# A change to a kernel

A Trainium2 kernel in Tile. Each change is traced through the code before it is run; then its result is given, and at the end why.

## The inputs

From the reference program:

~~~python
D_MODEL = 1024
BATCH = 1
SEQ = 2048
DEPTH = 1
EPS = 1e-6
N_HEADS_ATT = 8
N_KV_HEADS = 2
HEAD_DIM_ATT = 64
GROUP_SIZE = N_HEADS_ATT // N_KV_HEADS
WINDOW = 128
BLOCK = 128
N_HEADS_M = 4
HEAD_DIM_M = 128
CHUNK = 128
CONV_WIDTH = 3
ATT_Q = N_HEADS_ATT * HEAD_DIM_ATT
ATT_KV = N_KV_HEADS * HEAD_DIM_ATT
M_W = N_HEADS_M * HEAD_DIM_M
MIX_WIDTH = ATT_Q + M_W
N_GATES = 4 * N_HEADS_M
IN_SIZES = [ATT_Q, ATT_KV, ATT_KV, M_W, M_W, M_W, M_W, N_GATES]
IN_COLS = int(sum(IN_SIZES))
IN_SPLITS = [int(s) for s in np.cumsum(IN_SIZES)[:-1]]
D_FF = ((8 * D_MODEL // 3 + 255) // 256) * 256
N_MOD = 6
kernel_name = "hymba_style_attn_mlstm_encoder_layer"
_drawn_inputs = setup_inputs
def setup_inputs(seed: int = 0) -> dict:
    key = jax.random.key(seed)
    ks = jax.random.split(key, 20)
    nrm = lambda k, shape, scale: jax.random.normal(k, shape, jnp.float32) * scale
    gain = lambda k, shape: 1.0 + 0.02 * jax.random.normal(k, shape, jnp.float32)
    fb = jnp.linspace(3.0, 6.0, N_HEADS_M, dtype=jnp.float32)
    b_gates = jnp.concatenate([
        nrm(ks[8], (DEPTH, N_HEADS_M), 0.1),
        fb + nrm(ks[9], (DEPTH, N_HEADS_M), 0.1),
        nrm(ks[10], (DEPTH, N_HEADS_M), 0.1),
        fb + nrm(ks[11], (DEPTH, N_HEADS_M), 0.1),
    ], axis=-1)
    return {
        "x": nrm(ks[0], (BATCH, SEQ, D_MODEL), 1.0),
        "c": nrm(ks[1], (BATCH, D_MODEL), 1.0),
        "w_mod": nrm(ks[2], (DEPTH, D_MODEL, N_MOD * D_MODEL), D_MODEL ** -0.5),
        "b_mod": nrm(ks[3], (DEPTH, N_MOD * D_MODEL), 0.02),
        "g_norm1": gain(ks[4], (DEPTH, D_MODEL)),
        "w_in": nrm(ks[5], (DEPTH, D_MODEL, IN_COLS), D_MODEL ** -0.5),
        "conv_w": nrm(ks[6], (DEPTH, CONV_WIDTH, 2 * M_W), CONV_WIDTH ** -0.5),
        "conv_b": nrm(ks[7], (DEPTH, 2 * M_W), 0.02),
        "b_gates": b_gates,
        "sink": nrm(ks[12], (DEPTH, N_HEADS_ATT), 0.5),
        "g_attn_out": gain(ks[13], (DEPTH, ATT_Q)),
        "g_mlstm_out": gain(ks[14], (DEPTH, M_W)),
        "w_out": nrm(ks[15], (DEPTH, MIX_WIDTH, D_MODEL), MIX_WIDTH ** -0.5),
        "g_norm2": gain(ks[16], (DEPTH, D_MODEL)),
        "w_ffn_in": nrm(ks[17], (DEPTH, D_MODEL, 2 * D_FF), D_MODEL ** -0.5),
        "w_ffn_out": nrm(ks[18], (DEPTH, D_FF, D_MODEL), D_FF ** -0.5),
        "g_final": gain(ks[19], (D_MODEL,)),
    }
def setup_inputs(seed=0):
    import zlib
    import numpy as np
    out = dict(_drawn_inputs(seed))
    spreads = {}
    factors = {'g_norm1': 6.535,
     'conv_b': 200.0,
     'sink': 8.0,
     'g_attn_out': 63.798,
     'g_mlstm_out': 100.645,
     'g_norm2': 13.715,
     'g_final': 22.283}
    for name, (base, spread) in spreads.items():
        noise = np.random.default_rng([zlib.crc32(name.encode()), seed]).standard_normal(out[name].shape)
        drawn = base * np.exp(spread * noise) if base else spread * noise
        out[name] = __import__('jax').numpy.asarray(drawn.astype(out[name].dtype))
    for name, factor in factors.items():
        out[name] = (out[name] * factor).astype(out[name].dtype)
    return out
~~~

## The kernel

This version passes the check below. Parts that the changes do not touch are left out, as marked.

~~~python
import math
from collections import deque
from contextlib import ExitStack
from itertools import islice
import concourse.bass as bass
import concourse.tile as tile
from concourse import mybir
from concourse.masks import make_identity
from concourse._compat import with_exitstack
F32 = mybir.dt.float32
F32R = mybir.dt.float32r
BF16 = mybir.dt.bfloat16
I32 = mybir.dt.int32
AF = mybir.ActivationFunctionType
ALU = mybir.AluOpType
MUL, ADD, SUB, MAX, MIN = ALU.mult, ALU.add, ALU.subtract, ALU.max, ALU.min
PSUM = bass.MemoryType.PSUM
DRAM = bass.MemoryType.DRAM
P = 128
T = 2048
D = 1024
KT = D // P
NT = T // P
NB = T // 512
DFF = 2816
HA, KV, HD = 8, 2, 64
# ... lines 27 to 31 left out
def hybrid_layer_kernel(
    ctx: ExitStack, tc: tile.TileContext,
    x, c, w_mod, b_mod, g_norm1, w_in, conv_w, conv_b, b_gates, sink,
    g_attn_out, g_mlstm_out, w_out, g_norm2, w_ffn_in, w_ffn_out, g_final, out,
):
    nc = tc.nc
    pe, dve, act, pool, sp = nc.tensor, nc.vector, nc.scalar, nc.gpsimd, nc.sync
    x, out = x[0], out[0]
    w_mod, w_in, w_out = w_mod[0], w_in[0], w_out[0]
    w_ffn_in, w_ffn_out = w_ffn_in[0], w_ffn_out[0]
    cp = ctx.enter_context(tc.tile_pool(name="const", bufs=1))
    dp = ctx.enter_context(tc.tile_pool(name="dram", bufs=1, space=DRAM))
    pp = ctx.enter_context(tc.tile_pool(name="psum", bufs=2, space=PSUM))
    def bank(tag, name):
        return pp.tile([P, 512], F32, tag=tag, name=name, bufs={"g": 2, "a": 2, "b": 1, "c": 2, "d": 1}[tag])
    def mm3(o, lh, ll, rh, rl, first, last):
        pe.matmul(o, lh, rh, start=first, stop=False)
        pe.matmul(o, lh, rl, start=False, stop=False)
        pe.matmul(o, ll, rh, start=False, stop=last)
    vst_d = dp.tile([T, KV, 2, HD], F32, name="vst_d")
    vaug_d = dp.tile([T, HM, 129], F32, name="vaug_d")
    qk_d = dp.tile([2, HM, NB, P, 512], F32, name="qk_d")
    qst_d = dp.tile([HA, P, T], F32, name="qst_d")
    kst_d = dp.tile([KV, 2, P, T], F32, name="kst_d")
    mxa_d = dp.tile([NT, 512, P], F32, name="mxa_d")
    mxm_d = dp.tile([HM, NT, P, P], F32, name="mxm_d")
    og_d = dp.tile([NT, HM, P, P], F32, name="og_d")
    x1_d = dp.tile([T, D], F32, name="x1_d")
    st_d = dp.tile([2, P], F32, name="st_d")
# ... lines 61 to 66 stand in the diff
    dve.memset(ones_r.bitcast(F32), 1.0)
    ones = ones_r.bitcast(F32)
    cols = cp.tile([P, 112], F32, name="cols")
    sc_col = cp.tile([P, KT], F32, name="sc_col")
    mod = cp.tile([P, 6, KT], F32, name="mod")
    gs1 = cp.tile([P, KT], F32, name="gs1")
    gs2 = cp.tile([P, KT], F32, name="gs2")
    cvw = cp.tile([P, 3, KT], F32, name="cvw")
# ... lines 75 to 85 stand in the diff
        dve.tensor_scalar(hh, vv, -0.5, None, MUL)
        for _ in range(3):
            dve.tensor_tensor(a, y, y, MUL)
            dve.tensor_tensor(a, a, hh, MUL)
            dve.scalar_tensor_tensor(y, a, 1.5, y, ADD, MUL)
        return y
    fill = deque()
    def pull(n=1):
        while n > 0 and fill:
            if next(fill[0], None) is None:
                fill.popleft()
            else:
                n -= 1
    def finish_fill(g):
        while any(f is g for f in fill):
            pull()
    def split(src, hi, lo):
        act.activation(hi, src, AF.Copy)
        dve.tensor_tensor(lo, src, hi.bitcast(F32), SUB)
    xs, s2s = ExitStack(), ExitStack()
    hp = ctx.enter_context(tc.tile_pool(name="big", bufs=1, side="left"))
    def big(i, name, shape=(P, 2, 512), dt=F32R):
        return hp.tile(list(shape), dt, tag=f"big{i}", name=name)
    class Kt:
        def __init__(self, n, name):
            self.t = [[big(8 * n + 4 * z + i, name) for i in range(4)] for z in range(2)]
# ... lines 112 to 133 stand in the diff
    wm_slots = deque(range(8, 16))
    def load_mod(m, z):
        r = []
        for k in range(0, KT, 2):
            w = big(wm_slots[0], "wmod", (P, 2, 512), F32)
            wm_slots.rotate(-1)
            sp.dma_start(w, w_mod[k * P:(k + 2) * P, m * D + z * 512:m * D + (z + 1) * 512]
                         .rearrange("(k p) c -> p k c", p=P))
            r.append(w)
        return r
    def mod_sum(pl, m, z, ws_, n_pe):
        acc = pl.tile([P, 512], F32, tag="macc", name="macc")
        for k in range(n_pe, KT):
            w = ws_[k // 2][:, k % 2, :]
# ... lines 148 to 151 left out
        if n_pe:
            ps = bank("b", "modrow")
            for k in range(n_pe):
                pe.matmul(ps[:1, :], sc_col[:, k:k + 1], ws_[k // 2][:, k % 2, :], start=k == 0, stop=False)
            pe.matmul(ps[:1, :], ones[:, 0:1], acc, start=False, stop=True)
            row = pl.tile([1, 512], F32, tag="mrow", name="mrow", bufs=1)
            act.activation(row, ps[:1, :], AF.Copy)
            ps = bank("b", "modps")
            for k in range(4):
                pe.matmul(ps[:, k:k + 1], row[:, k * P:(k + 1) * P], ones[:1, 0:1], start=True, stop=True)
        else:
            ps = bank("d", "modps")
# ... lines 164 to 166 left out
    def mod_bias(m, z, ps):
        o = O_BM + m * KT + 4 * z
        dve.tensor_tensor(mod[:, m, 4 * z:4 * z + 4], ps[:, :4], cols[:, o:o + 4], ADD)
    wslots = deque()
    def load_w(src, shape, gate=None):
        pl, i = wslots[0]
        wslots.rotate(-1)
        r = pl.tile([P, D], F32, tag="wraw", name="wraw", bufs=1)
        hi = pl.tile([P, D], F32R, tag=f"w{i}h", name="whi", bufs=1)
        lo = pl.tile([P, D], F32R, tag=f"w{i}l", name="wlo", bufs=1)
        v = lambda t: t.rearrange("p (a b) -> p a b", a=shape[0])
        sp.dma_start(v(r), src)
        if gate is not None:
            pool.tensor_tensor(v(r), v(r), gate, MUL)
        act.activation(hi, r, AF.Copy)
        pool.tensor_tensor(lo, r, hi.bitcast(F32), SUB)
        return v(hi), v(lo)
# ... lines 184 to 193 stand in the diff
        rows = s1.tile([112, P], F32, name="rows", bufs=1)
        sp.dma_start(c8, c.rearrange("o (a b) -> (o a) b", b=P))
        wm = {(1, 0): load_mod(1, 0)}
        for src, o, n in ((c, O_C, 8), (g_norm1, O_G1, 8), (g_norm2, O_G2, 8), (conv_b, O_CB, 8),
                          (conv_w[0], O_CW, 24), (b_mod, O_BM, 48), (g_attn_out, O_GA, 4), (g_mlstm_out, O_GM, 4)):
            sp.dma_start(rows[o:o + n, :], src.rearrange("o (a b) -> (o a) b", b=P))
        ps = bank("a", "colps")
        pe.transpose(ps[:, :KT], c8, ident[:KT, :KT])
        cc8 = s1.tile([P, KT], F32, name="cc8", bufs=1)
        th = s1.tile([P, KT], F32, name="th", bufs=1)
        dve.tensor_copy(cc8, ps[:, :KT])
        act.activation(th, cc8, AF.Tanh, scale=0.5)
        dve.scalar_tensor_tensor(sc_col, th, 1.0, cc8, ADD, MUL)
        dve.tensor_scalar(sc_col, sc_col, 0.5, None, MUL)
        ps = bank("a", "colps")
        pe.transpose(ps[:, :112], rows, ident[:112, :112])
        dve.tensor_copy(cols, ps[:, :112])
        dve.tensor_scalar(cvw, cols[:, O_CW:O_CW + 24].rearrange("p (j k) -> p j k", j=3), 0.5, None, MUL)
        dve.tensor_scalar(cvb, cols[:, O_CB:O_CB + KT], 0.5, None, MUL)
# ... lines 213 to 218 left out
        bg = s1.tile([P, 16], F32, name="bg", bufs=1)
        sp.dma_start(bg, b_gates[0].partition_broadcast(P))
        def load_x(n):
            r = []
            for i in range(4):
                t = (big(20 + 4 * n + i, "xt", (P, D), F32) if n in (1, 2) else
                     s1.tile([P, D], F32, tag="x4", name="xt", bufs=4))
                sp.dma_start(t, x[(4 * n + i) * P:(4 * n + i + 1) * P, :])
                r.append(t)
            return r
        NA, NV = 272, 384
        wh = sw.tile([P, KT, NA + NV], F32R, name="wnh", bufs=1)
        wl = sw.tile([P, KT, NA + NV], F32R, name="wnl", bufs=1)
        BD = (slice(0, 4), slice(4, 8))
        def start_mod(z):
# ... lines 234 to 236 left out
            for m, n_pe in ((1, 0), (0, 4)):
                mod_sum(s1, m, z, wm[m, z], n_pe)
            dve.scalar_tensor_tensor(gs1[:, BD[z]], mod[:, 1, BD[z]], 1.0, cols[:, O_G1 + 4 * z:O_G1 + 4 * z + 4], ADD, MUL)
        def load_nat(z):
            w4 = w_in[z * 512:(z + 1) * 512].rearrange("(k p) c -> p k c", p=P)
            r = [big(16 + 4 * z, "wnr", (P, 4, 144), F32)] + [big(17 + 4 * z + i, "wnr", (P, 2, 512), F32) for i in range(2)]
# ... lines 243 to 247 left out
        def split_nat(z, r):
            ks = BD[z]
            act.activation(wh[:, ks, :144], r[0], AF.Copy)
            dve.tensor_tensor(wl[:, ks, :144], r[0], wh[:, ks, :144].bitcast(F32), SUB)
            for i in range(4):
                k, v = 4 * z + i, r[1 + i // 2][:, i % 2]
                act.activation(wh[:, k, 144:], v, AF.Copy)
                (pool, dve)[i % 2].tensor_tensor(wl[:, k, 144:], v, wh[:, k, 144:].bitcast(F32), SUB)
        def norm1(n, xt):
            hT.append(Kt(n, f"hT{n}"))
            return norm_block(s1, xt, gs1, mod[:, 0, :], hT[n])
        def nat_mm(n, i, pa, pv, ks):
            for o, cs in ((pa[:, :NA], slice(0, NA)), (pv[:, :NV], slice(NA, NA + NV))):
                for k in ks:
                    lh, ll = (hT[n](s, k, slice(i * P, (i + 1) * P)) for s in (0, 1))
                    mm3(o, lh, ll, wh[:, k, cs], wl[:, k, cs], k == 0, k == KT - 1)
        gn = cp.tile([P, 2, 2, HM, NT], F32, name="gn")
        bgv = bg.rearrange("p (d y h) -> p y d h", d=2, y=2)
        xts = [load_x(0)]
        start_mod(0)
# ... lines 268 to 274 stand in the diff
        start_mod(1)
        split_nat(1, wn[1])
        deque(g0, 0)
        xts += [load_x(1), load_x(2)]
        for n in range(NB):
            if n + 1 < NB:
                deque(norm1(n + 1, xts[n + 1] if n < 2 else load_x(3)), 0)
            else:
                xs.close()
                wp = ctx.enter_context(tc.tile_pool(name="w", bufs=1, side="left", reuse_waits="tile"))
                wslots.extend([(wp, 0), (wp, 1)])
                w_first = proj_cols(C_KM)
            for i in range(4):
                tt = 4 * n + i
                if n == 0 and i < 3:
                    pa, pv = ops[i]
                    nat_mm(n, i, pa, pv, range(4, KT))
                else:
                    pa, pv = bank("g", "pa"), bank("a", "pv")
                    nat_mm(n, i, pa, pv, range(KT))
                vs = sw.tile([P, KV, 2, HD], F32R, tag="vs", name="vs", bufs=1)
                va = sw.tile([P, HM, 129], F32, tag="va", name="va")
                pav = pa[:, :128].rearrange("p (k d) -> p k d", k=KV)
                act.activation(vs[:, :, 0, :], pav, AF.Copy)
                dve.tensor_tensor(vs[:, :, 1, :], pav, vs[:, :, 0, :].bitcast(F32), SUB)
                dve.tensor_tensor(gn[:, :, :, :, tt], pa[:, 128:144].rearrange("p (d y h) -> p y d h", d=2, y=2), bgv, ADD)
                act.activation(va[:, 0, :128], pa[:, 144:272], AF.Copy)
                act.activation(va[:, 1:, :128], pv[:, :384].rearrange("p (h d) -> p h d", d=128), AF.Copy)
                pool.memset(va[:, :, 128:129], 1.0)
# ... lines 304 to 309 stand in the diff
                pe.matmul(ps, w[i == 2][:, k, :], hT[n](i == 1, k), start=(k == 0 and i == 0),
                          stop=(k == KT - 1 and i == 2))
                yield True
    def conv_tile(j, h, w=None):
        w = w or proj_cols((C_QM, C_KM)[j] + h * P)
        kk = j * HM + h
        w0, w1, w2 = (cvw[:, i, kk:kk + 1] for i in range(3))
        edge = s2.tile([P, 2 * NB], F32, tag="edge", name="edge")
        prev = None
        def finish(a, n):
            t = s2.tile([P, 512], F32, tag="ctanh", name="ctanh")
            act.activation(t, a, AF.Tanh)
            dve.scalar_tensor_tensor(a, t, 1.0, a, ADD, MUL)
            sp.dma_start(qk_d[j, h, n], a)
        for n in range(NB):
            ps = bank("g", "gps")
            yield from proj_mm(ps, w, n)
            a = s2.tile([P, 512], F32, tag="cacc", name="cacc", bufs=3)
            act.activation(a, ps, AF.Identity, bias=cvb[:, kk:kk + 1], scale=w1)
            act.activation(edge[:, 2 * n:2 * n + 2], ps[:, 0:512:511], AF.Copy)
            dve.scalar_tensor_tensor(a[:, 1:], ps[:, :511], w0, a[:, 1:], MUL, ADD)
            dve.scalar_tensor_tensor(a[:, :511], ps[:, 1:], w2, a[:, :511], MUL, ADD)
            if prev is not None:
                dve.scalar_tensor_tensor(a[:, 0:1], edge[:, 2 * n - 1:2 * n], w0, a[:, 0:1], MUL, ADD)
                dve.scalar_tensor_tensor(prev[:, 511:512], edge[:, 2 * n:2 * n + 1], w2, prev[:, 511:512], MUL, ADD)
                finish(prev, n - 1)
            prev = a
        finish(prev, NB - 1)
    def qk_att(pl, tags, j):
        w = proj_cols(C_QA + j * P)
        for n in range(NB):
            ps = bank("g", "gps")
            yield from proj_mm(ps, w, n)
            ts = slice(n * 512, (n + 1) * 512)
            hi = pl.tile([P, 512], F32R, tag=tags[0][0], name="qhi", bufs=tags[0][1])
            lo = pl.tile([P, 512], F32R, tag=tags[1][0], name="qlo", bufs=tags[1][1])
            s = 0.125 if j < 4 else 1.0
            act.activation(hi, ps, AF.Copy, scale=s)
            dve.scalar_tensor_tensor(lo, ps, s, hi.bitcast(F32), MUL, SUB)
            for i in range(2):
                rs = slice(i * 64, (i + 1) * 64)
                if j < 4:
                    sp.dma_start(qst_d[2 * j + i, 0:64, ts], hi[rs].bitcast(F32))
                    sp.dma_start(qst_d[2 * j + i, 64:128, ts], lo[rs].bitcast(F32))
                else:
                    for z in range(2):
                        sp.dma_start(kst_d[i, 0, z * 64:(z + 1) * 64, ts], hi[rs].bitcast(F32))
                        sp.dma_start(kst_d[i, 1, z * 64:(z + 1) * 64, ts], lo[rs].bitcast(F32))
    def o_tiles(heads, blocks, ws_):
        if not ws_:
            ws_.extend(proj_cols(C_OM + h * P) for h in heads)
        for n in blocks:
            for h, w in zip(heads, ws_):
                ps = bank("g", "gps")
                yield from proj_mm(ps, w, n)
                t = wp.tile([P, 512], F32, tag="oth", name="oth")
                act.activation(t, ps, AF.Tanh, scale=0.5)
# ... lines 367 to 373 left out
    def mod_steps(m):
        for z in range(2):
            acc = s2.tile([P, 512], F32, tag="macc", name="macc", bufs=1)
            for k in range(KT):
                w = s2.tile([P, 512], F32, tag="wmod", name="wmod")
                sp.dma_start(w, w_mod[k * P:(k + 1) * P, m * D + z * 512:m * D + (z + 1) * 512])
# ... lines 380 to 383 left out
                if k < KT - 1:
                    yield True
            hi = s2.tile([P, 512], F32R, tag="macch", name="macch", bufs=1)
            lo = s2.tile([P, 512], F32R, tag="maccl", name="maccl", bufs=1)
            split(acc, hi, lo)
            later.append([4, lambda z=z, hi=hi, lo=lo: mod_row(m, z, hi, lo)])
            yield True
    def mod_row(m, z, hi, lo):
        ps = bank("a", "modrow")
        pe.matmul(ps, ones_r, hi, start=True, stop=False)
        pe.matmul(ps, ones_r, lo, start=False, stop=True)
        row = s2.tile([P, 512], F32, tag="macch", name="mrow", bufs=1)
        act.activation(row, ps, AF.Copy)
        for k in range(4):
            rk = row[:, k * P:(k + 1) * P]
            dve.tensor_tensor_reduce(out=rk, in0=rk, in1=ident, op0=MUL, op1=ADD, scale=1.0, scalar=0.0,
                                     accum_out=mod[:, m, 4 * z + k:4 * z + k + 1])
        if z:
            o = O_BM + m * KT
            dve.tensor_tensor(mod[:, m, :], mod[:, m, :], cols[:, o:o + KT], ADD)
    def mlstm(h, mods, nb, nf):
        DS = float(128 ** -0.5)
        row = lambda d, cc: d * 64 + h * NT + cc
        cb = s2.tile([P, NT, 129], F32, tag="cb", name="cb", bufs=1)
        eTv = eT.rearrange("p (d r) -> p d r", d=2)
        def load_v(n):
            va = s2.tile([P, 4, 129], F32, tag="mv", name="mv", bufs=2)
# ... lines 411 to 436 left out
        for cc in list(range(NT - 1, 0, -1)) + [0]:
# ... lines 438 to 441 left out
            new = None
            if cc:
                new = (cc, *k_chunk(blk[n][0][:, i * P:(i + 1) * P], blk[n][1][:, i, :], 1, cc))
# ... lines 445 to 482 left out
        def products(cc, sc, qs, va_c, kv, cf):
# ... lines 484 to 503 left out
            hst, ssq = out_[n]
# ... lines 505 to 512 left out
            jk = s2.tile([P, P], BF16, tag="mjk", name="mjk", bufs=1)
# ... lines 514 to 526 left out
        for cc in range(NT + 1):
            tick()
            next(mods, None)
            new = None
            if cc < NT:
                new = scores(cc)
# ... lines 533 to 536 left out
    def att_loads(bi, kv):
        k0, k1 = max(0, bi - 1), min(NT - 1, bi + 1)
        nk = k1 - k0 + 1
        ks = slice(k0 * P, (k1 + 1) * P)
# ... lines 541 to 547 left out
    class Unit:
# ... lines 549 to 573 left out
        def transpose(self, i):
            if i >= self.nk:
                return
            tp = bank("ccb"[i], "atp")
            for g in range(4):
                pe.transpose(tp[:, g * P:(g + 1) * P], self.p[g][:, i * P:(i + 1) * P], ident)
            hi = s3.tile([P, 512], F32R, tag="apth", name="apth", bufs=3)
            lo = s3.tile([P, 512], F32R, tag="aptl", name="aptl", bufs=3)
            split(tp, hi, lo)
            self.pt.append((hi, lo))
        def values(self, i):
# ... lines 585 to 588 left out
            hi, lo = self.pt[i]
# ... lines 590 to 592 left out
                t = s3.tile([64, 512], F32, tag="at", name="at")
# ... lines 594 to 597 left out
    ps = bank("c", "gps")
# ... lines 599 to 602 left out
    dve.memset(s2.tile([P, 512], F32, tag="ctanh", name="gt3")[:, 0:1], 0.0)
# ... lines 604 to 608 left out
    ig, fg = gt("ig"), gt("fg")
# ... lines 610 to 659 left out
    act.activation(it, ux, AF.Exp, bias=mc[:, 0:1], scale=-1.0)
    dve.tensor_scalar(it, it, float(128 ** -0.5), None, MUL)
    dve.tensor_tensor(em, b, ux, ADD)
    act.activation(em, em, AF.Exp, scale=-1.0)
    act.activation(wr, r, AF.Exp, bias=mc[:, 1:2])
# ... lines 665 to 668 left out
    def gates_end():
        ps = bank("c", "gps2")
        for j, s in enumerate((r, wr, em)):
            pe.transpose(ps[:, j * P:(j + 1) * P], s, ident)
        for j, o in enumerate((rT, wT, eT)):
# ... lines 674 to 677 left out
    for h in range(HM):
        fill.extend(convs[h])
# ... lines 680 to 682 left out
    first = [qk_att(s2, tags2, j) for j in (4, 0, 1)]
    fill.extend(first)
# ... lines 685 to 689 left out
    for _ in range(6):
# ... lines 691 to 694 left out
    assert not fill and not later
    dve.scalar_tensor_tensor(gs2, mod[:, 4, :], 1.0, cols[:, O_G2:O_G2 + KT], ADD, MUL)
    sp.dma_start(gate_d[0].rearrange("(k p) -> p k", p=P), mod[:, 2, :])
    sp.dma_start(gate_d[1].rearrange("(k p) -> p k", p=P), mod[:, 5, :])
    s2s.close()
    s3s, mxs = ExitStack(), ExitStack()
    s3 = s3s.enter_context(tc.tile_pool(name="s3", bufs=2, side="right", reuse_waits="tile"))
    bias = s3.tile([P, HA, 3 * P], BF16, name="abias", bufs=1)
    skb = s3.tile([P, HA], F32, name="skb", bufs=1)
    nsk = s3.tile([P, HA], F32, name="nsk", bufs=1)
    sp.dma_start(skb, sink[0].partition_broadcast(P))
# ... lines 706 to 712 left out
    for h in range(HA):
        dve.tensor_scalar(bias[:, h, :], d2, -(2.0 ** -(h + 1)), None, MUL)
    tags3 = (("qhi", 2), ("qlo", 2))
    second = [qk_att(s3, tags3, j) for j in (2, 3)]
    fill.extend(second)
    BO = tuple(reversed(range(NB)))
    TO = [4 * n + i for n in BO for i in range(4)]
    wo23 = []
    lasts = [o_tiles((2, 3), (n,), wo23) for n in BO]
    fill.extend([o_tiles((h,), range(NB), []) for h in (0, 1)] + lasts)
    order = [(bi, kv) for kv in range(KV) for bi in range(NT)]
    ahead = att_loads(*order[0])
    pull(44)
    u1 = u2 = None
    for s_ in range(len(order) + 2):
        if s_ + 1 == NT:
# ... lines 729 to 731 left out
        if s_ < len(order):
            u0 = Unit(*ahead)
            if s_ + 1 < len(order):
                ahead = att_loads(*order[s_ + 1])
        for g in range(4):
# ... lines 737 to 739 left out
            if u2 and g < 3:
                u2.values(g)
# ... lines 742 to 747 left out
            pull(2 if i < 2 else 1)
        u2, u1 = u1, u0
    s3s.close()
    xp = ctx.enter_context(tc.tile_pool(name="xp", bufs=2, side="left", reuse_waits="tile"))
    mx = mxs.enter_context(tc.tile_pool(name="mx", bufs=2, side="right", reuse_waits="tile"))
    def mix_load(tt):
        raw = mx.tile([P, KT, P], F32, tag="mraw", name="mraw")
        sp.dma_start(raw[:, 0:4, :], mxa_d[tt].rearrange("(k p) t -> p k t", p=P))
        sp.dma_start(raw[:, 4:8, :], mxm_d[:, tt].rearrange("h p t -> p h t"))
        og = mx.tile([P, 4, P], F32, tag="og", name="og", bufs=1)
        sp.dma_start(og, og_d[tt].rearrange("h p t -> p h t"))
        xr = mx.tile([P, D], F32, tag="xr", name="xr")
# ... lines 760 to 772 stand in the diff
        mh = mx.tile([P, KT, P], F32R, tag="mh", name="mh")
        ml = mx.tile([P, KT, P], F32R, tag="ml", name="ml")
        for ks in (slice(4, 8), slice(0, 4)):
            act.activation(mh[:, ks, :], raw[:, ks, :], AF.Copy)
# ... lines 777 to 783 stand in the diff
        js = slice(j * 512, (j + 1) * 512)
        wo.append(Kt(3 - j, f"wo{j}"))
        for k in range(0, KT, 2):
            r = xp.tile([P, 2, 512], F32, tag="xt", name="wor", bufs=4)
            sp.dma_start(r, w_out[k * P:(k + 2) * P, js].rearrange("(k p) c -> p k c", p=P))
            hi, lo = (wo[j].t[z][k // 2] for z in range(2))
            pool.tensor_tensor(r, r, g1b[:, js].unsqueeze(1).to_broadcast([P, 2, 512]), MUL)
            act.activation(hi, r, AF.Copy)
            dve.tensor_tensor(lo, r, hi.bitcast(F32), SUB)
    finish_fill(lasts[0])
    mixes = deque([mix_load(TO[0])])
    pull(24)
    nxt = mix_scale(*mixes.popleft())
    mixes.append(mix_load(TO[1]))
    w_out_half(0)
    finish_fill(lasts[1])
# ... lines 800 to 816 stand in the diff
            po = bank("g", "ops")
            for k in range(KT):
                mm3(po, mh[:, k, :], ml[:, k, :], wo[j](0, k), wo[j](1, k), k == 0, k == KT - 1)
                yield True
            dve.tensor_tensor(xr[:, js], xr[:, js], po, ADD)
        sp.dma_start(x1_d[tt * P:(tt + 1) * P, :], xr)
    norms = deque()
# ... lines 824 to 831 stand in the diff
                nxt = mix_scale(*mixes.popleft())
            if i == 2 and tt + 2 < NT:
                mixes.append(mix_load(TO[tt + 2]))
            if norms and i % 4 == 1 and next(norms[0], None) is None:
                norms.popleft()
        while fill:
            pull()
# ... lines 839 to 928 stand in the diff
def kernel(**inputs):
    import numpy as _np
    import concourse.bacc as _bacc
    import concourse.tile as _tile
    from concourse import mybir as _mybir
    from concourse.bass_utils import run_bass_kernel_spmd as _run
    nc = _bacc.Bacc("TRN2", target_bir_lowering=False, num_devices=1, dynamic_dma_scratch_size=1024)
    arrays, args = {}, []
    for name in _INS:
        a = _np.ascontiguousarray(inputs[name])
        arrays[f"in_{name}_dram"] = a
        args.append(nc.dram_tensor(f"in_{name}_dram", a.shape, _mybir.dt.from_np(a.dtype), kind="ExternalInput").ap())
    for i, (shape, dtype) in enumerate(_OUTS):
        dt = _mybir.dt.from_np(_np.dtype(dtype))
        args.append(nc.dram_tensor(f"out_{i}_dram", shape, dt, kind="ExternalOutput").ap())
# ... lines 944 to 948 left out
~~~

## The check

Each version is built for the chip and then run in the instruction-level simulator with its race detector on. The run must end, and the outputs must be finite and agree with the reference within bounds. A version can fail by a data race, a semaphore race, a deadlock, NaN or inf, wrong values, a read of memory that it has not written, or a refusal by the build. The simulator fills memory that was never written with NaN and refuses most reads of bytes that still belong to an earlier tile. Tile gives a tile its slot at its first write; tiles of one tag take their slots in the order in which the code first writes them, while other ready work may be reordered; a deadlock over slots is found when the kernel is built.

## Change 1, to the kernel above

~~~diff
--- before.py
+++ after.py
@@ -61,6 +61,8 @@
     rw_d = dp.tile([3, P], F32, name="rw_d")
     bc_d = dp.tile([HM, NT, 4, P], F32, name="bc_d")
     gate_d = dp.tile([2, D], F32, name="gate_d")
+    hop_d = dp.tile([2, 7, 4, P, 512], F32, name="hop_d")
+    a_d = dp.tile([2, DFF // P, P, T // 2], F32, name="a_d")
     ident = cp.tile([P, P], F32, name="ident")
     make_identity(nc, ident)
     ones_r = cp.tile([P, P], F32R, name="ones_r")
@@ -75,11 +77,9 @@
     cvb = cp.tile([P, KT], F32, name="cvb")
     gml = cp.tile([P, HM], F32, name="gml")
     O_C, O_G1, O_G2, O_CB, O_CW, O_BM, O_GA, O_GM = 0, 8, 16, 24, 32, 56, 104, 108
-    def rsqrt(pl, v, n, d, tag):
-        vv = pl.tile([P, n], F32, tag=tag + "v", name=tag + "v")
-        hh = pl.tile([P, n], F32, tag=tag + "h", name=tag + "h")
-        yi = pl.tile([P, n], I32, tag=tag + "y", name=tag + "y")
-        a = pl.tile([P, n], F32, tag=tag + "a", name=tag + "a")
+    def rsqrt(pl, v, n, d, tag, bufs=2):
+        vv, hh, yi, a = (pl.tile([P, n], dt, tag=tag + i, name=tag + i, bufs=bufs)
+                         for i, dt in (("v", F32), ("h", F32), ("y", I32), ("a", F32)))
         y = yi.bitcast(F32)
         dve.tensor_scalar(vv, v, 1.0 / d, EPS, MUL, ADD)
         dve.tensor_scalar(yi, vv.bitcast(I32), -0.5, 1597463007.0, MUL, ADD)
@@ -112,22 +112,24 @@
         def __call__(self, z, k, sl=slice(None)):
             return self.t[z][k // 2][:, k % 2, sl]
     hT = []
-    def norm_block(pl, xt, gs, shift, dst, tags="bd"):
+    def normalised(pl, xt):
         ssq = pl.tile([P, 4], F32, tag="ssq", name="ssq")
         for i in range(4):
-            jk = pl.tile([P, D], BF16, tag="ntmp", name="junk", bufs=2)
+            jk = pl.tile([P, D], BF16, tag="junk", name="junk", bufs=1)
             act.activation(jk, xt[i], AF.Square, accum_out=ssq[:, i:i + 1])
         r = rsqrt(pl, ssq, 4, D, "rs")
         for i in range(4):
             dve.tensor_scalar(xt[i], xt[i], r[:, i:i + 1], None, MUL)
-        for _ in range(4):
-            yield True
+    def turned(t, xt, k, tag, gs, shift):
+        ps = bank(tag, "trn")
+        for i in range(4):
+            pe.transpose(ps[:, i * P:(i + 1) * P], xt[i][:, k * P:(k + 1) * P], ident)
+        act.activation(t, ps, AF.Identity, bias=shift[:, k:k + 1], scale=gs[:, k:k + 1])
+    def norm_block(pl, xt, gs, shift, dst):
+        normalised(pl, xt)
         for k in range(KT):
-            ps = bank(tags[k % 2], "trn")
-            for i in range(4):
-                pe.transpose(ps[:, i * P:(i + 1) * P], xt[i][:, k * P:(k + 1) * P], ident)
             t = pl.tile([P, 512], F32, tag="ntmp", name="ntmp", bufs=2)
-            act.activation(t, ps, AF.Identity, bias=shift[:, k:k + 1], scale=gs[:, k:k + 1])
+            turned(t, xt, k, "bd"[k % 2], gs, shift)
             dve.tensor_copy(dst(0, k), t)
             dve.tensor_tensor(dst(1, k), t, dst(0, k).bitcast(F32), SUB)
             yield True
@@ -184,10 +186,6 @@
     def proj_cols(c0):
         return load_w(w_in[:, c0:c0 + P].rearrange("(k p) c -> p k c", p=P), (KT, P))
     maskb = cp.tile([P, 2, P], F32, name="maskb")
-    rT = cp.tile([P, P], F32, name="rT")
-    wT = cp.tile([P, P], F32, name="wT")
-    eT = cp.tile([P, P], F32, name="eT")
-    dec = cp.tile([P, P], F32, name="dec")
     s1 = xs.enter_context(tc.tile_pool(name="sx", bufs=2, side="left", reuse_waits="tile"))
     with tc.tile_pool(name="sw", bufs=2, side="right", reuse_waits="tile") as sw:
         c8 = s1.tile([8, P], F32, name="c8", bufs=1)
@@ -268,7 +266,7 @@
         wn = [load_nat(z) for z in range(2)]
         split_nat(0, wn[0])
         g0 = norm1(0, xts[0])
-        deque(islice(g0, 8), 0)
+        deque(islice(g0, 4), 0)
         ops = {i: (bank("gga"[i], "pa"), bank("acc"[i], "pv")) for i in range(3)}
         for i in range(3):
             nat_mm(0, i, *ops[i], range(4))
@@ -304,6 +302,7 @@
                 sp.dma_start(vst_d[tt * P:(tt + 1) * P], vs.bitcast(F32))
                 sp.dma_start(vaug_d[tt * P:(tt + 1) * P], va)
     s2 = s2s.enter_context(tc.tile_pool(name="s2", bufs=2, side="right", reuse_waits="tile"))
+    rT, wT, eT, dec = (s2.tile([P, P], F32, name=n, bufs=1) for n in ("rT", "wT", "eT", "dec"))
     def proj_mm(ps, w, n):
         for k in range(KT):
             for i in range(3):
@@ -760,13 +759,13 @@
         sp.dma_start(xr, x[tt * P:(tt + 1) * P, :])
         sq = mx.tile([P, 4, P], F32, tag="msq", name="msq", bufs=1)
         act.activation(sq, raw[:, 0:4, :], AF.Square)
-        ss = mx.tile([P, P], F32, tag="mss", name="mss")
+        ss = mx.tile([P, P], F32, tag="mss", name="mss", bufs=1)
         dve.tensor_reduce(ss, sq.rearrange("p k t -> p t k"), axis=mybir.AxisListType.X, op=ADD)
         return tt, raw, og, xr, ss
     def mix_scale(tt, raw, og, xr, ss):
         ps = bank("b", "aps")
         pe.matmul(ps[:, :P], ones, ss, start=True, stop=True)
-        r = rsqrt(mx, ps[:, :P], P, 512, "ar")
+        r = rsqrt(mx, ps[:, :P], P, 512, "ar", 1)
         dve.scalar_tensor_tensor(raw[:, 4:8, :], og, 1.0, raw[:, 4:8, :], ADD, MUL)
         for k in range(4):
             dve.scalar_tensor_tensor(raw[:, k, :], raw[:, k, :], cols[:, O_GA + k:O_GA + k + 1], r, MUL, MUL)
@@ -777,7 +776,7 @@
         for e, ks in ((pool, slice(4, 8)), (dve, slice(0, 4))):
             e.tensor_tensor(ml[:, ks, :], raw[:, ks, :], mh[:, ks, :].bitcast(F32), SUB)
         return tt, xr, mh, ml
-    g1b = mx.tile([P, D], F32, name="g1b", bufs=1)
+    g1b = wp.tile([P, D], F32, tag="wraw", name="g1b", bufs=1)
     sp.dma_start(g1b, gate_d[0].partition_broadcast(P))
     wo = []
     def w_out_half(j):
@@ -800,17 +799,50 @@
     w_out_half(1)
     while fill:
         pull()
-    hf = [None, None]
-    def load_x1(n):
-        r = []
+    OPS = ("B11", "B21", "T2", "T3", "T1", "T4", "B22")
+    def norm2(hh, z, tags):
+        n = BO[2 * hh + z]
+        xt = [xp.tile([P, D], F32, tag="xt", name="x1t", bufs=4) for _ in range(4)]
         for i in range(4):
-            t = xp.tile([P, D], F32, tag="xt", name="x1t", bufs=4)
-            sp.dma_start(t, x1_d[(4 * n + i) * P:(4 * n + i + 1) * P, :])
-            r.append(t)
-        return r
-    def norm2(n, slot, tags="bd"):
-        hf[slot] = Kt(1 - slot, f"hf{slot}")
-        return norm_block(xp, load_x1(n), gs2, mod[:, 3, :], hf[slot], tags)
+            sp.dma_start(xt[i], x1_d[(4 * n + i) * P:(4 * n + i + 1) * P, :])
+        normalised(xp, xt)
+        op = {o: hop_d[hh, i] for i, o in enumerate(OPS)}
+        new = lambda: xp.tile([P, 512], F32, tag="n2", name="n2", bufs=5)
+        for _ in range(4):
+            yield True
+        if z == 0:
+            for k in range(KT):
+                t = new()
+                turned(t, xt, k, tags[k % 2], gs2, mod[:, 3, :])
+                sp.dma_start(op["B11" if k < 4 else "B21"][k % 4], t)
+                yield True
+        else:
+            for k in range(4):
+                b11, b21, b12, b22, t3 = (new() for _ in range(5))
+                sp.dma_start(b11, op["B11"][k])
+                sp.dma_start(b21, op["B21"][k])
+                turned(b12, xt, k, tags[0], gs2, mod[:, 3, :])
+                yield True
+                turned(b22, xt, k + 4, tags[1], gs2, mod[:, 3, :])
+                sp.dma_start(op["B22"][k], b22)
+                dve.tensor_tensor(t3, b22, b12, SUB)
+                sp.dma_start(op["T3"][k], t3)
+                dve.tensor_tensor(b12, b12, b11, SUB)
+                sp.dma_start(op["T1"][k], b12)
+                dve.tensor_tensor(b11, b22, b12, SUB)
+                sp.dma_start(op["T2"][k], b11)
+                dve.tensor_tensor(b21, b11, b21, SUB)
+                sp.dma_start(op["T4"][k], b21)
+                yield True
+    def load_ops(hh, us):
+        for u in us:
+            hl = [[big(4 * u + 2 * z + i, OPS[u]) for i in range(2)] for z in range(2)]
+            for i in range(2):
+                hi, lo = hl[0][i], hl[1][i]
+                sp.dma_start(lo.bitcast(F32), hop_d[hh, u, 2 * i:2 * i + 2].rearrange("k p t -> p k t"))
+                act.activation(hi, lo.bitcast(F32), AF.Copy)
+                dve.tensor_tensor(lo, lo.bitcast(F32), hi.bitcast(F32), SUB)
+            yield hl
     def out_proj(tt, xr, mh, ml):
         for j in range(2):
             js = slice(j * 512, (j + 1) * 512)
@@ -824,8 +856,7 @@
     for tt in range(NT):
         fill.append(out_proj(*nxt))
         if tt in (5, 9):
-            n = (tt - 5) // 4
-            norms.append(norm2(BO[n], n, "cd"))
+            norms.append(norm2(0, (tt - 5) // 4, "cd"))
         for i in range(16):
             pull(1)
             if i == 0 and mixes:
@@ -839,90 +870,159 @@
     while norms:
         for _ in norms.popleft():
             pass
+    hop = list(load_ops(0, range(7)))
     hand.close()
     mxs.close()
-    with tc.tile_pool(name="ff", bufs=2, side="right", reuse_waits="tile") as ff:
-        g2b = ff.tile([P, D], F32, name="g2b", bufs=1)
-        gfb = ff.tile([P, D], F32, name="gfb", bufs=1)
-        sp.dma_start(g2b, gate_d[1].partition_broadcast(P))
-        sp.dma_start(gfb, g_final.partition_broadcast(P))
+    with tc.tile_pool(name="ff", bufs=1, side="right", reuse_waits="tile") as ff:
         NJ = DFF // P
-        wslots.extend([(ff, 2), (ff, 3)])
-        def act_pair(j):
-            wg, wu = (load_w(w_ffn_in[:, o + j * P:o + (j + 1) * P].rearrange("(k p) c -> p k c", p=P),
-                             (KT, P)) for o in (0, DFF))
-            q = j % 5
-            ah, al = (big(16 + 4 * z + q, "a" + "hl"[z]) if q < 4 else
-                      ff.tile([P, 2, 512], F32R, tag="a" + "hl"[z], name="a" + "hl"[z], bufs=1) for z in range(2))
-            tmp = []
-            for n in range(2):
-                ps = bank("g", "fg")
-                for k in range(KT):
-                    mm3(ps, wg[0][:, k, :], wg[1][:, k, :], hf[n](0, k), hf[n](1, k), k == 0, k == KT - 1)
-                t = ff.tile([P, 512], F32, tag="ft", name="ft", bufs=3)
-                act.activation(t, ps, AF.Tanh, scale=0.5)
-                dve.scalar_tensor_tensor(t, t, 1.0, ps, ADD, MUL)
-                tmp.append(t)
-            for n in range(2):
-                ps = bank("a", "fu")
-                for k in range(KT):
-                    mm3(ps, wu[0][:, k, :], wu[1][:, k, :], hf[n](0, k), hf[n](1, k), k == 0, k == KT - 1)
-                t = tmp[n]
-                dve.scalar_tensor_tensor(t, t, 0.5, ps, MUL, MUL)
-                split(t, ah[:, n, :], al[:, n, :])
+        ring = deque([(hp, f"big{i}") for i in range(28, 32)] + [(wp, f"w{i}{z}") for i in range(2) for z in "hl"]
+                     + [(ff, f"r{i}") for i in range(4)])
+        def ring_tile(name, shape=(P, 2, 512)):
+            pl, tag = ring[0]
+            ring.rotate(-1)
+            return pl.tile(list(shape), F32R, tag=tag, name=name, bufs=1)
+        def ot(name, shape=(P, 512), dt=F32):
+            return ff.tile(list(shape), dt, tag="ot", name=name, bufs=8)
+        def weights(j):
+            src = lambda up, z: w_ffn_in[z * 512:(z + 1) * 512, up * DFF + j * P:up * DFF + (j + 1) * P] \
+                .rearrange("(k p) c -> p k c", p=P)
+            v = lambda t: t.rearrange("p (k c) -> p k c", k=4)
+            a11, a12, s2_, s3_, s1_, a22, s4_ = (ring_tile(n) for n in ("A11", "A12", "S2", "S3", "S1", "A22", "S4"))
+            raw = lambda t: t[:, 1, :].bitcast(F32)
+            a21 = wp.tile([P, 512], F32, tag="oth", name="A21", bufs=1)
+            sp.dma_start(v(raw(a11)), src(0, 0))
+            sp.dma_start(v(a21), src(1, 0))
+            sp.dma_start(v(raw(a22)), src(1, 1))
+            sp.dma_start(v(raw(a12)), src(0, 1))
+            def part(t, f, e):
+                act.activation(t[:, 0, :], f, AF.Copy)
+                e.tensor_tensor(t[:, 1, :], f, t[:, 0, :].bitcast(F32), SUB)
+            def comb(f, g, op):
+                t = ff.tile([P, 512], F32, tag="sf", name="sf", bufs=2)
+                pool.tensor_tensor(t, f, g, op)
+                return t
+            f1 = comb(a21, raw(a22), ADD)
+            f2 = comb(f1, raw(a11), SUB)
+            part(s1_, f1, dve)
+            f3 = comb(raw(a11), a21, SUB)
+            part(a11, raw(a11), dve)
+            part(s3_, f3, dve)
+            f4 = comb(raw(a12), f2, SUB)
+            part(a12, raw(a12), dve)
+            part(s2_, f2, dve)
+            part(a22, raw(a22), pool)
+            part(s4_, f4, dve)
+            return a11, a12, s2_, s3_, s1_, a22, s4_
+        banks = deque("gaca")
+        def pair(hh, j, ws_, hop):
+            def prod(u):
+                ps = bank(banks[0], "fp")
+                banks.rotate(-1)
+                w, (hi, lo) = ws_[u], hop[u]
+                for k in range(4):
+                    ks = slice(k * P, (k + 1) * P)
+                    mm3(ps, w[:, 0, ks], w[:, 1, ks], hi[k // 2][:, k % 2, :], lo[k // 2][:, k % 2, :], k == 0, k == 3)
+                return ps
+            s1_, g0, t0, u2, u3, up1, t1 = (ot(n) for n in ("s1", "g0", "t0", "u2", "u3", "up1", "t1"))
+            act.activation(s1_, prod(0), AF.Copy)
+            dve.tensor_tensor(g0, prod(1), s1_, ADD)
+            act.activation(t0, g0, AF.Tanh, scale=0.5)
+            dve.scalar_tensor_tensor(g0, t0, 1.0, g0, ADD, MUL)
+            dve.tensor_tensor(u2, prod(2), s1_, ADD)
+            dve.tensor_tensor(u3, prod(3), u2, ADD)
+            p5 = prod(4)
+            dve.tensor_tensor(up1, p5, u3, ADD)
+            dve.tensor_tensor(u2, p5, u2, ADD)
+            dve.tensor_tensor(u3, u3, prod(5), SUB)
+            pool.tensor_tensor(u3, u3, g0, MUL)
+            sp.dma_start(a_d[hh, j, :, 0:512], u3)
+            dve.tensor_tensor(u2, prod(6), u2, ADD)
+            act.activation(t1, u2, AF.Tanh, scale=0.5)
+            dve.scalar_tensor_tensor(u2, t1, 1.0, u2, ADD, MUL)
+            pool.tensor_tensor(up1, up1, u2, MUL)
+            sp.dma_start(a_d[hh, j, :, 512:1024], up1)
+        nxt_w = weights(0)
+        norms = deque([norm2(1, 0, "bd"), norm2(1, 1, "bd")])
+        for hh in range(2):
+            for j in range(NJ):
+                ws_ = nxt_w
+                if hh == 0 or j + 1 < NJ:
+                    nxt_w = weights((j + 1) % NJ)
+                pair(hh, j, ws_, hop)
+                for _ in range(2):
+                    if hh == 0 and j > 0 and norms and next(norms[0], None) is None:
+                        norms.popleft()
+            if hh == 0:
+                assert not norms
+                hop = list(load_ops(1, range(7)))
+        g2h = wp.tile([P, D], F32, tag="wraw", name="g2h", bufs=1)
+        sp.dma_start(g2h, gate_d[1].partition_broadcast(P))
+        dve.tensor_scalar(g2h, g2h, 0.5, None, MUL)
+        gfb = [ff.tile([P, 512], F32, tag="sf", name="gfb", bufs=2) for _ in range(2)]
+        for m in range(2):
+            sp.dma_start(gfb[m], g_final[m * 512:(m + 1) * 512].partition_broadcast(P))
+        w2 = []
+        def load_w2(k):
+            def new(i, name):
+                s_ = 2 * k + i - 4
+                if s_ < 0:
+                    return xp.tile([P, D], F32R, tag="xt", name=name, bufs=4)
+                return big(s_, name, (P, D)) if s_ < 28 else ring_tile(name, (P, D))
+            hi, lo = new(0, "w2h"), new(1, "w2l")
+            sp.dma_start(lo.bitcast(F32), w_ffn_out[k * P:(k + 1) * P, :])
+            act.activation(hi, lo.bitcast(F32), AF.Copy)
+            dve.tensor_tensor(lo, lo.bitcast(F32), hi.bitcast(F32), SUB)
+            w2.append((hi, lo))
+        def load_a(t0, nt, k):
+            hh, o = divmod(t0 * P, T // 2)
+            ah, al = (ot(n, (P, nt * P), F32R) for n in ("ah", "al"))
+            sp.dma_start(al.bitcast(F32), a_d[hh, k, :, o:o + nt * P])
+            act.activation(ah, al.bitcast(F32), AF.Copy)
+            dve.tensor_tensor(al, al.bitcast(F32), ah.bitcast(F32), SUB)
             return ah, al
-        def finish(hh, fa):
-            for i in range(8):
-                tt = TO[hh * 8 + i]
-                z = fa[i]
-                ssq = xp.tile([P, 1], F32, tag="fssq", name="fssq")
-                jk = xp.tile([P, D], BF16, tag="ntmp", name="junk", bufs=2)
-                act.activation(jk, z, AF.Square, accum_out=ssq)
-                r = rsqrt(xp, ssq, 1, D, "fr")
-                dve.scalar_tensor_tensor(z, z, r[:, 0:1], gfb, MUL, MUL)
-                sp.dma_start(out[tt * P:(tt + 1) * P, :], z)
-        NG = NJ // 4 * 4
-        old = None
-        for hh in range(2):
-            for j0 in range(0, NG, 4):
-                ac = [act_pair(j) for j in range(j0, j0 + 4)]
-                if j0 == 0:
-                    if old is not None:
-                        finish(0, old)
-                    fa = []
-                    for i in range(8):
-                        z = big(24 + i, "fa", (P, D), F32)
-                        sp.dma_start(z, x1_d[TO[hh * 8 + i] * P:(TO[hh * 8 + i] + 1) * P, :])
-                        fa.append(z)
-                for m in range(4):
-                    ms = slice(m * 256, (m + 1) * 256)
-                    w2 = load_w(w_ffn_out[j0 * P:(j0 + 4) * P, ms].rearrange("(k p) c -> p k c", p=P), (4, 256),
-                                g2b[:, ms].unsqueeze(1).to_broadcast([P, 4, 256]))
-                    for i in range(8):
-                        ps = bank("c", "fo")
-                        n, o = divmod(i, 4)
-                        os_ = slice(o * P, (o + 1) * P)
-                        for k in range(4):
-                            mm3(ps[:, :256], ac[k][0][:, n, os_], ac[k][1][:, n, os_], w2[0][:, k, :], w2[1][:, k, :],
-                                k == 0, k == 3)
-                        dve.tensor_tensor(fa[i][:, ms], fa[i][:, ms], ps[:, :256], ADD)
-            ac = [act_pair(j) for j in range(NG, NJ)]
-            if hh == 0:
-                for n in range(2):
-                    deque(norm2(BO[2 + n], n), 0)
-            w2 = [load_w(w_ffn_out[j * P:(j + 1) * P, :].rearrange("p (a c) -> p a c", a=2), (2, 512),
-                         g2b.rearrange("p (a c) -> p a c", a=2)) for j in range(NG, NJ)]
-            for i in range(8):
-                n, o = divmod(i, 4)
-                os_ = slice(o * P, (o + 1) * P)
+        eight = deque("gagacbcd")
+        t0 = 0
+        for nt in (3, 3, 2, 3, 3, 2):
+            last = t0 + nt == NT
+            KL = 3 if last else 0
+            ps = []
+            for _ in range(2 * nt):
+                ps.append(bank(eight[0], "fo"))
+                eight.rotate(-1)
+            def mms(i, k, a):
+                os_ = slice(i * P, (i + 1) * P)
                 for m in range(2):
-                    ps = bank("c", "fo")
-                    for k in range(NJ - NG):
-                        mm3(ps, ac[k][0][:, n, os_], ac[k][1][:, n, os_], w2[k][0][:, m, :], w2[k][1][:, m, :],
-                            k == 0, k == NJ - NG - 1)
-                    dve.tensor_tensor(fa[i][:, m * 512:(m + 1) * 512], fa[i][:, m * 512:(m + 1) * 512], ps, ADD)
-            old = fa
-        finish(1, old)
+                    ms = slice(m * 512, (m + 1) * 512)
+                    mm3(ps[2 * i + m], a[0][:, os_], a[1][:, os_], w2[k][0][:, ms], w2[k][1][:, ms], k == 0, k == NJ - 1)
+            for k in range(NJ - KL):
+                if t0 == 0:
+                    load_w2(k)
+                a = load_a(t0, nt, k)
+                for i in range(nt):
+                    mms(i, k, a)
+            tail = [load_a(t0, nt, k) for k in range(NJ - KL, NJ)]
+            for i in range(nt):
+                for k, a in enumerate(tail):
+                    mms(i, NJ - KL + k, a)
+                tt = TO[t0 + i]
+                ts = slice(tt * P, (tt + 1) * P)
+                ssq = xp.tile([P, 2], F32, tag="fssq", name="fssq")
+                z = []
+                for m in range(2):
+                    ms = slice(m * 512, (m + 1) * 512)
+                    xh = xp.tile([P, 512], F32, tag="n2", name="xh", bufs=5)
+                    sp.dma_start(xh, x1_d[ts, ms])
+                    tm = (wp, ff)[m].tile([P, 512], F32, tag=("oth", "tm")[m], name="tm", bufs=1)
+                    dve.tensor_tensor(tm, ps[2 * i + m], g2h[:, ms], MUL)
+                    (dve if last else pool).tensor_tensor(xh, xh, tm, ADD)
+                    act.activation(tm, xh, AF.Square, accum_out=ssq[:, m:m + 1])
+                    z.append(xh)
+                dve.tensor_tensor(ssq[:, 0:1], ssq[:, 0:1], ssq[:, 1:2], ADD)
+                r = rsqrt(xp, ssq[:, 0:1], 1, D, "fr")
+                for m in range(2):
+                    dve.scalar_tensor_tensor(z[m], z[m], r[:, 0:1], gfb[m], MUL, MUL)
+                    sp.dma_start(out[ts, m * 512:(m + 1) * 512], z[m])
+            t0 += nt
 _INS = ['x', 'c', 'w_mod', 'b_mod', 'g_norm1', 'w_in', 'conv_w', 'conv_b', 'b_gates', 'sink',
         'g_attn_out', 'g_mlstm_out', 'w_out', 'g_norm2', 'w_ffn_in', 'w_ffn_out', 'g_final']
 _OUTS = [((1, 2048, 1024), 'float32')]
~~~

### Trace

1. The hunks in order.
 - DRAM tiles `hop_d` [2,7,4,P,512] and `a_d` [2,22,P,1024] are added.
 - `rsqrt` gets `bufs`. `norm_block` is split into `normalised` and `turned`, and a `junk` tag is added.
 - `rT, wT, eT, dec` move from `cp` to `s2`. `islice(g0, 8)` becomes 4.
 - `mss` and the `ar*` tags go to one buffer. `g1b` moves to `wp` tag `wraw`.
 - `norm2` writes seven operand sets to `hop_d`, and `load_ops` reads them into big0..27.
 - The FFN is rewritten with `ring`, `ot`, `sf`, `tm`, `weights`, `pair`, resident `w2`, and PSUM groups from `eight`.

2. `islice`: the old code yielded 4 times and then once per k, so 8 nexts covered k=0..3. Four idle yields are gone, so 4 nexts cover k=0..3. k=4 starts in `deque(g0, 0)`, after `start_mod(1)` has written the upper half of gs1. It closes.

3. Are `rT..dec` read after `s2s.close()`? Their printed uses, `gates_end` and `mlstm` (`eT`), come before the close. They have four names and one buffer each. Left-out lines are not guessed at.

4. Is the algebra right? Let A11 and A12 be the gate for the two K halves, and A21 and A22 the up rows.
 - The code has f1=A21+A22=S1, f2=S1-A11=S2, f3=A11-A21=S3, f4=A12-S2=S4.
 - In `norm2`, t3=B22-B12=T3, b12=B12-B11=T1, b11=B22-T1=T2, b21=T2-B21=T4.
 - The list `A11,A12,S2,S3,S1,A22,S4` meets `B11,B21,T2,T3,T1,T4,B22`, the seven Winograd products.
 - In `pair`, g0=A11B11+A12B21 is gate z=0. u2=P1+S2T2 and u3=u2+S3T3. up1=u3+S1T1 is up z=1, and u3-A22T4 is up z=0. u2+S1T1+S4B22 is gate z=1.
 All four are right. The silu factor 0.5 sits in `g2h`.

5. Are raw bytes overwritten early in `weights`? `part(a11, raw(a11))` comes after f2 and f3. `part(a12..)` comes after f4, and `part(a22..)` after f1. `part` writes hi before it puts lo over f. The order holds, and Tile tracks these overlaps.

6. Slots of `sf` (2): f1 and f2 take both. f3 waits for f1, whose readers are f2 and `part(s1_)`, both earlier in code. f4 reads f2, so it needs f3's slot, freed by `part(s3_, f3, dve)`. Slots come from a free pool, so f4 takes that one and there is no cycle.

7. Ring of 12 with 7 per call, and `weights(j+1)` emitted before `pair(j)`.
 - weights(0) takes 0..6; weights(1) takes 7..11,0,1. Its A22 waits for A11(0), whose last reader is `prod(0)` of pair(0).
 - Does pair(0) need anything from weights(1)? It needs its own ring tiles, `hop`, `ot` and PSUM, nothing of weights(1), so it can be scheduled while that DMA is blocked.
 - weights(2) takes 2..8. Slots 7 and 8 wait for pair(1) prods 0 and 1, which need A11(1) and A12(1); those are completed through A22(1), released by pair(0).
 - The chain always goes backward. The single `oth` slot for A21 is freed by f3, on the same chain.

8. `ot` (8): seven per pair, written in code order. The next s1 takes the eighth slot and the rest follow releases. `load_a` takes two, and the tail three pairs, six in all. No hold-up.

9. `norm2` counts. z=0 takes 4+8 yields and an end. z=1 takes 4+4*2 and an end, so 26 nexts. The ff loop gives 21*2=42, so `assert not norms` holds. For hh=0, norm2 starts at tt=5 when x1 of TO[0..3] is written, and at tt=9 when TO[4..7] is. `n2` has five slots and z=1 takes exactly five per k. B11 and B21 are read from `hop_d` after z=0 wrote them.

10. PSUM. `pair` uses g, a, c, a while the norms use b and d. `eight` = g,a,g,a,c,b,c,d has exactly 2,2,2,1,1 banks. The groups take 6, 6, 4 entries, and no group asks a tag for more than it has: the second is c,d,g,a,g,a. Each accumulation has a bank of its own, so a `start` clears no open neighbour, as the Trainium skill's PSUM page requires.

11. Engines. `pool` calls touch only SBUF (`comb`, `part(a22..)`, `u3*g0`, `up1*u2`, `xh+tm`). PSUM goes through DVE or ACT, with at most one PSUM input each. This meets the PSUM page's rule that GpSimd has no PSUM access.

12. Final phase. t0=0,3,6,8,11,14; `divmod` gives hh=0 offsets 0,384,768 and hh=1 the same, inside 1024. `load_w2`: k=0,1 use four `xt` slots; k=2 gives s_=0,1; k=21 gives 38,39. s_ 28..39 are twelve `ring_tile`s, all distinct. `gfb` holds both `sf` slots and no `weights` follows. `g2h` holds `wraw`, and no load_w follows. Each lo is DMA'd before it is read.

13. Space, in bytes.
 - ff stage: big 131072; wp 4096+16384+2048=22528; xp 16384+2048+10240+about 640=29312; ff 16384+16384+4096+2048=38912; visible cp about 3968. The sum is 225792.
 - Passing code at mx: big 131072, wp 22528, xp about 21120, cp about 6016, mx 46080, together 226816.
 The hidden constants are common to both, so the new ff stage is smaller than a stage that fitted. At mx the change is +8192-2048-6656, below the old figure. s1 and s2 gain 2048 each, which cp gives back.

14. `g1b` in `wraw` (one buffer): could a `load_w` follow it in code? If `lasts[0]` first called `proj_cols` after g1b, its raw tile would wait for `w_out_half(1)`. That needs `xt` slots held until wo0 can take hT3's slots, which wait on that very load: a cycle. The fill holds 192+192 yields before `lasts[0]`; `pull(44)` and 34 trips come first. The pull counts on lines 737-747 are partly left out, so this does not close by printed lines. From `finish_fill(lasts[0])` followed by `pull(24)`, the load probably has already happened.

15. mx single buffers: a `mix_load` always follows the previous `mix_scale` (i=0, then i=2), so one `ss` is live. The `ar*` tiles end inside `mix_scale`.

16. Weighing: no printed line gives a certain fault. The riskiest new access is the `g1b` write into `wraw`, open only by unseen pull counts, which would be a deadlock. Next is the ring write of A22(1) over A11(0), closed by pair(0)'s independence of weights(1). The forecast is a pass, with deadlock as the main alternative.

Verdict before the run: it passes the check (chance of passing: 80 in 100).

### Result

The version deadlocked.

~~~text
DeadlockException: Deadlock detected!
Tile wraw_10207 (needed by I-10210, InstDMACopy from kernel.py::180) is waiting for a slot of tag 'wraw' (without tag= or offset=, a tile's tag is its name) of pool 'w' (bufs=1); all of that tag's slots are held by g1b_10202.
Tile mss_10354 (needed by I-10355, InstTensorReduce from kernel.py::763) is waiting for a slot of tag 'mss' (without tag= or offset=, a tile's tag is its name) of pool 'mx' (bufs=1); all of that tag's slots are held by mss_10286.
Tile wo0_10356 (needed by I-10367, InstActivation from kernel.py::790) is waiting for a slot of tag 'big24' of pool 'big' (bufs=1); all of that tag's slots are held by hT3_1115.
Tile wo0_10357 (needed by I-10372, InstActivation from kernel.py::790) is waiting for a slot of tag 'big25' of pool 'big' (bufs=1); all of that tag's slots are held by hT3_1116.
Tile wor_10420 (needed by I-10421, InstDMACopy from kernel.py::787) is waiting for a slot of tag 'xt' of pool 'xp' (bufs=4); all of that tag's slots are held by wor_10364, wor_10369, wor_10374, wor_10379.
Tile mraw_10589 (needed by I-10590, InstDMACopy from kernel.py::754) is waiting for a slot of tag 'mraw' (without tag= or offset=, a tile's tag is its name) of pool 'mx' (bufs=2); all of that tag's slots are held by mraw_10277, mraw_10345.
Tile xr_10594 (needed by I-10595, InstDMACopy from kernel.py::759) is waiting for a slot of tag 'xr' (without tag= or offset=, a tile's tag is its name) of pool 'mx' (bufs=2); all of that tag's slots are held by xr_10282, xr_10350.
Tile wo0_10358 (needed by I-10377, InstActivation from kernel.py::790) is waiting for a slot of tag 'big26' of pool 'big' (bufs=1); all of that tag's slots are held by hT3_1117.
Tile wo0_10359 (needed by I-10382, InstActivation from kernel.py::790) is waiting for a slot of tag 'big27' of pool 'big' (bufs=1); all of that tag's slots are held by hT3_1118.
[cut]
~~~

## Trying a fix

Step 14 found this fault: wraw_10207, a `load_w` raw tile, waits for g1b_10202, the only `wraw` slot, and the wo0 tiles wait for hT3_1115 to hT3_1118. `g1b` must be written after the last `load_w`; `finish_fill(lasts[0])` guarantees that, since `wo23` is then filled.

~~~diff
--- before.py
+++ after.py
@@ -777,6 +777,4 @@
             e.tensor_tensor(ml[:, ks, :], raw[:, ks, :], mh[:, ks, :].bitcast(F32), SUB)
         return tt, xr, mh, ml
-    g1b = wp.tile([P, D], F32, tag="wraw", name="g1b", bufs=1)
-    sp.dma_start(g1b, gate_d[0].partition_broadcast(P))
     wo = []
     def w_out_half(j):
@@ -791,4 +789,6 @@
             dve.tensor_tensor(lo, r, hi.bitcast(F32), SUB)
     finish_fill(lasts[0])
+    g1b = wp.tile([P, D], F32, tag="wraw", name="g1b", bufs=1)
+    sp.dma_start(g1b, gate_d[0].partition_broadcast(P))
     mixes = deque([mix_load(TO[0])])
     pull(24)
~~~

After `finish_fill(lasts[0])` the later `lasts` reuse `wo23`, so no raw tile follows `g1b` in `wraw`, and both `w_out_half` calls still come after its write. The later `g2h` finds both halves done. No space total changes. The `mss`, `mraw`, `xr` and `xt` waits are likely downstream of the stalled projections. The main risk is a second fault in the rewritten FFN, which this deadlock would have hidden. Chance of passing: 76 in 100.

The patched version was refused by the build.

~~~text
DOES NOT COMPILE: [INTERNAL_ERROR] [NCC_INLA001] Unhandled exception with message: === BIR verification failed ===
Reason: Instruction output is consumed by FP32r matmult I-12388 but is not rounded to FP32r
Instruction: I-12320
Opcode: DMACopy
Instruction Source: (DMACopy: I-12320)Source Kernel "kernel:"File "kernel.py",line 893
Output index: 0
Argument AP:
Access Pattern: [[1024,128],[128,4],[1,128]]
Offset: 512
Memory Location: {A11_12312}@SB<0,111616>(128x4096)#Internal DebugInfo: <A11_12312||[128, 2, 512]>
[cut]
~~~

### A second try, on top of the first

The run shows the first cause was right: the deadlock is gone, and a refusal that it hid now shows. The message is cut; its printed part names DMA I-12320, into A11_12312 at element offset 512 of 1024, and matmul I-12388. That half is `raw(a11)`, the later lo. `part` rewrites it as F32R before `prod(0)`, yet the verifier still counts the plain DMA as a writer for the FP32r matmul. The change introduced this in-place staging. Here A11's tile needs only rounded writers, with raw bytes in another F32 tile. A12 and A22 share the slip, as does `load_w2`. Raw data fits idle tags: `wraw` and `tm` for weights, `xt` for operands, `n2` for w2 halves, and `ot` for activations.

~~~diff
--- before.py
+++ after.py
@@ -840,7 +840,8 @@
             for i in range(2):
                 hi, lo = hl[0][i], hl[1][i]
-                sp.dma_start(lo.bitcast(F32), hop_d[hh, u, 2 * i:2 * i + 2].rearrange("k p t -> p k t"))
-                act.activation(hi, lo.bitcast(F32), AF.Copy)
-                dve.tensor_tensor(lo, lo.bitcast(F32), hi.bitcast(F32), SUB)
+                r = xp.tile([P, 2, 512], F32, tag="xt", name="hopr", bufs=4)
+                sp.dma_start(r, hop_d[hh, u, 2 * i:2 * i + 2].rearrange("k p t -> p k t"))
+                act.activation(hi, r, AF.Copy)
+                dve.tensor_tensor(lo, r, hi.bitcast(F32), SUB)
             yield hl
     def out_proj(tt, xr, mh, ml):
@@ -889,10 +890,12 @@
             v = lambda t: t.rearrange("p (k c) -> p k c", k=4)
             a11, a12, s2_, s3_, s1_, a22, s4_ = (ring_tile(n) for n in ("A11", "A12", "S2", "S3", "S1", "A22", "S4"))
-            raw = lambda t: t[:, 1, :].bitcast(F32)
+            r2 = wp.tile([P, 2, 512], F32, tag="wraw", name="wfr", bufs=1)
+            r11, r22 = r2[:, 0, :], r2[:, 1, :]
+            r12 = ff.tile([P, 512], F32, tag="tm", name="wfr12", bufs=1)
             a21 = wp.tile([P, 512], F32, tag="oth", name="A21", bufs=1)
-            sp.dma_start(v(raw(a11)), src(0, 0))
+            sp.dma_start(v(r11), src(0, 0))
             sp.dma_start(v(a21), src(1, 0))
-            sp.dma_start(v(raw(a22)), src(1, 1))
-            sp.dma_start(v(raw(a12)), src(0, 1))
+            sp.dma_start(v(r22), src(1, 1))
+            sp.dma_start(v(r12), src(0, 1))
             def part(t, f, e):
                 act.activation(t[:, 0, :], f, AF.Copy)
@@ -902,14 +905,14 @@
                 pool.tensor_tensor(t, f, g, op)
                 return t
-            f1 = comb(a21, raw(a22), ADD)
-            f2 = comb(f1, raw(a11), SUB)
+            f1 = comb(a21, r22, ADD)
+            f2 = comb(f1, r11, SUB)
             part(s1_, f1, dve)
-            f3 = comb(raw(a11), a21, SUB)
-            part(a11, raw(a11), dve)
+            f3 = comb(r11, a21, SUB)
+            part(a11, r11, dve)
             part(s3_, f3, dve)
-            f4 = comb(raw(a12), f2, SUB)
-            part(a12, raw(a12), dve)
+            f4 = comb(r12, f2, SUB)
+            part(a12, r12, dve)
             part(s2_, f2, dve)
-            part(a22, raw(a22), pool)
+            part(a22, r22, pool)
             part(s4_, f4, dve)
             return a11, a12, s2_, s3_, s1_, a22, s4_
@@ -970,14 +973,18 @@
                 return big(s_, name, (P, D)) if s_ < 28 else ring_tile(name, (P, D))
             hi, lo = new(0, "w2h"), new(1, "w2l")
-            sp.dma_start(lo.bitcast(F32), w_ffn_out[k * P:(k + 1) * P, :])
-            act.activation(hi, lo.bitcast(F32), AF.Copy)
-            dve.tensor_tensor(lo, lo.bitcast(F32), hi.bitcast(F32), SUB)
+            for m in range(2):
+                ms = slice(m * 512, (m + 1) * 512)
+                r = xp.tile([P, 512], F32, tag="n2", name="w2r", bufs=5)
+                sp.dma_start(r, w_ffn_out[k * P:(k + 1) * P, ms])
+                act.activation(hi[:, ms], r, AF.Copy)
+                dve.tensor_tensor(lo[:, ms], r, hi[:, ms].bitcast(F32), SUB)
             w2.append((hi, lo))
         def load_a(t0, nt, k):
             hh, o = divmod(t0 * P, T // 2)
             ah, al = (ot(n, (P, nt * P), F32R) for n in ("ah", "al"))
-            sp.dma_start(al.bitcast(F32), a_d[hh, k, :, o:o + nt * P])
-            act.activation(ah, al.bitcast(F32), AF.Copy)
-            dve.tensor_tensor(al, al.bitcast(F32), ah.bitcast(F32), SUB)
+            r = ot("ar", (P, nt * P))
+            sp.dma_start(r, a_d[hh, k, :, o:o + nt * P])
+            act.activation(ah, r, AF.Copy)
+            dve.tensor_tensor(al, r, ah.bitcast(F32), SUB)
             return ah, al
         eight = deque("gagacbcd")
~~~

Every F32R operand in the rewritten part is now written only by ACT, DVE or Pool with an F32R output, and DMAs fill separate F32 tiles. Space totals stay, as each raw tile fits an existing slot. The `load_a` tail holds at most six operands and one live raw tile of eight `ot` slots; `wraw` and `tm` wait only for earlier splits. A further build refusal, or a numeric or slot fault hidden so far, remains the main risk. Chance of passing: 77 in 100.

The patched version passed the check.

The pass confirms both moves for the check; no version ran on a chip. The deadlock is cured, and the new staging clears the refusal. No hunk of it was tested alone.

"`wraw` and `tm` wait only for earlier splits" is false: the first `wfr` also waits for the reads of `g1b`. "One live raw tile" is no bound: `ar` has no limit of its own. In the printed code the split already wrote rounded values over the raw bytes before the matmuls read them, so the second move meets the build's rule and leaves the operands' values as they were.

## Why change 1 failed

The deadlock follows from the stated order of first writes within one tag. `g1b` comes first in code in a one-buffer tag, so a `load_w` that a lazy generator runs later waits for its last reader, in `w_out_half(1)`. The `wo0` tiles that come before that reader wait for `hT3`, which the projections behind the blocked load still have to read, so the cycle closes. Before the change, `g1b` lay in `mx` under its own name and left `wraw` free.

The refusal is a second fault. By its text, the output of an instruction that an FP32r matmul consumes must be rounded to FP32r. In the printed code a later rounded write to the same bytes did not satisfy it. Before the change, `load_w` and `w_out_half` loaded raw data into F32 tiles of their own, `wraw` and `wor`.

On a chip. The build stops while the instructions are being ordered, so no program exists and nothing reaches a chip.

On a chip. For the refusal, the build stops at the BIR verification, so nothing reaches a chip. The build stops while the instructions are being ordered, so no program exists and nothing reaches a chip.

The trace in hindsight. Step 14 went wrong. It found the exact cycle, then let it go with "the load probably has already happened". It treated `finish_fill(lasts[0])` followed by `pull(24)` as evidence of an early load. But `g1b` is written before that `finish_fill`, whose presence says that `lasts[0]`, or something ahead of it, may still be unstarted. No printed line makes it start earlier: the lazy `if not ws_:` runs at the first `next`, and `finish_fill` drains the deque from the front. That made the order an unprotected assumption, which should have ranked as the forecast. Step 16 repeated the error by resting the risk on "unseen pull counts".

Step 5 holds on the order of the bytes, and step 12 on each lo being loaded before it is read. Neither asked whether the build accepts a plain DMA into an operand of an FP32r matmul. In the rewritten part the patched version keeps the two apart.

To carry over. When a long-lived tile moves into a one-buffer tag that lazily run generators also use, check that every generator which can still allocate from that tag has passed its allocation before the tile's first write. If nothing printed ensures it, follow the tile's last reader for a way back to the blocked load. When raw data is loaded in place into an FP32r matmul operand, check the build's rounding rule as well as the order of the writes.
